# A change to a kernel

A Trainium2 kernel in Tile. Each change is traced through the code before it is run; then its result is given, and at the end why.

## The inputs

From the reference program:

~~~python
D_MODEL = 2048
BATCH = 1
SEQ = 512
DEPTH = 1
DEC_BATCH = 8
DEC_SEQ = 1
PAST_LEN = 4096
PAGE_SIZE = 128
MIX_DIM = D_MODEL
CONV_DIM = MIX_DIM // 2
CONV_GROUPS = 16
CONV_WIDTH = 3
GLA_HEADS = 4
GLA_V_DIM = MIX_DIM - CONV_DIM
GLA_QK_DIM = GLA_V_DIM // 2
GLA_DK = GLA_QK_DIM // GLA_HEADS
GLA_DV = GLA_V_DIM // GLA_HEADS
GATE_RANK = 16
GATE_TAU = 16.0
GLA_CHUNK = 64
D_FF = 5632
EPS = 1e-6
_S1 = CONV_DIM
_S2 = _S1 + CONV_DIM
_S3 = _S2 + CONV_DIM
_S4 = _S3 + GLA_QK_DIM
_S5 = _S4 + GLA_QK_DIM
_S6 = _S5 + GLA_V_DIM
_S7 = _S6 + GLA_V_DIM
IN_COLS = _S7 + GATE_RANK
kernel_name = "hybrid_shortconv_gla_convffn_step"
_drawn_inputs = setup_inputs
def setup_inputs(seed: int = 0) -> dict:
    key = jax.random.key(seed)
    ks = jax.random.split(key, 20)
    nrm = jax.random.normal
    f32 = jnp.float32
    return {
        "x_prompt": nrm(ks[0], (BATCH, SEQ, D_MODEL), f32),
        "x_sample": nrm(ks[1], (DEC_BATCH, DEC_SEQ, D_MODEL), f32),
        "state_conv": nrm(ks[2], (DEPTH, DEC_BATCH, CONV_WIDTH - 1, CONV_DIM), f32),
        "state_gla": 0.5 * nrm(ks[3], (DEPTH, DEC_BATCH, GLA_HEADS, GLA_DK, GLA_DV), f32),
        "state_ffn_conv": nrm(ks[4], (DEPTH, DEC_BATCH, CONV_WIDTH - 1, D_FF), f32),
        "norm_mix_g": 1.0 + 0.02 * nrm(ks[5], (DEPTH, D_MODEL), f32),
        "w_in": nrm(ks[6], (DEPTH, D_MODEL, IN_COLS), f32) * D_MODEL ** -0.5,
        "conv_w": nrm(ks[7], (DEPTH, CONV_WIDTH, CONV_DIM), f32) * CONV_WIDTH ** -0.5,
        "gate_w2": nrm(ks[8], (DEPTH, GATE_RANK, GLA_QK_DIM), f32) * GATE_RANK ** -0.5,
        "gate_b": 0.1 * nrm(ks[9], (DEPTH, GLA_QK_DIM), f32),
        "gla_norm_g": 1.0 + 0.02 * nrm(ks[10], (DEPTH, GLA_V_DIM), f32),
        "w_out": nrm(ks[11], (DEPTH, MIX_DIM, D_MODEL), f32) * MIX_DIM ** -0.5,
        "norm_ffn_g": 1.0 + 0.02 * nrm(ks[12], (DEPTH, D_MODEL), f32),
        "w_up": nrm(ks[13], (DEPTH, D_MODEL, 2 * D_FF), f32) * D_MODEL ** -0.5,
        "ffn_conv_w": nrm(ks[14], (DEPTH, CONV_WIDTH, D_FF), f32) * CONV_WIDTH ** -0.5,
        "ffn_conv_b": 0.02 * nrm(ks[15], (DEPTH, D_FF), f32),
        "w_down": nrm(ks[16], (DEPTH, D_FF, D_MODEL), f32) * D_FF ** -0.5,
        "final_norm_g": 1.0 + 0.02 * nrm(ks[17], (D_MODEL,), f32),
    }
def setup_inputs(seed=0):
    import zlib
    import numpy as np
    out = dict(_drawn_inputs(seed))
    spreads = {}
    factors = {'gla_norm_g': 8.0, 'norm_ffn_g': 2.92, 'ffn_conv_b': 6.702, 'final_norm_g': 2.827}
    for name, (base, spread) in spreads.items():
        noise = np.random.default_rng([zlib.crc32(name.encode()), seed]).standard_normal(out[name].shape)
        drawn = base * np.exp(spread * noise) if base else spread * noise
        out[name] = __import__('jax').numpy.asarray(drawn.astype(out[name].dtype))
    for name, factor in factors.items():
        out[name] = (out[name] * factor).astype(out[name].dtype)
    return out
~~~

## The kernel

This version passes the check below. Parts that the changes do not touch are left out, as marked.

~~~python
from collections import deque
from contextlib import ExitStack
import concourse.bass as bass
import concourse.tile as tile
from concourse import mybir
from concourse.masks import make_identity
from concourse._compat import with_exitstack
F32 = mybir.dt.float32
F32R = mybir.dt.float32r
U8 = mybir.dt.uint8
AF = mybir.ActivationFunctionType
ALU = mybir.AluOpType
PSUM = bass.MemoryType.PSUM
DRAM = bass.MemoryType.DRAM
P = 128
D = 2048
KD = D // P
NP = 512
NS = 8
T = NP + NS
HT = T // 2
NH = 4
DV = 256
RANK = 16
# ... lines 25 to 30 stand in the diff
@with_exitstack
def trunk_kernel(
    ctx: ExitStack, tc: tile.TileContext,
    x_prompt, x_sample, state_conv, state_gla, state_ffn_conv, norm_mix_g, w_in, conv_w,
    gate_w2, gate_b, gla_norm_g, w_out, norm_ffn_g, w_up, ffn_conv_w, ffn_conv_b, w_down,
    final_norm_g,
    y_prompt, y_sample, new_conv_p, new_gla_p, new_ffn_p, new_conv_s, new_gla_s, new_ffn_s,
):
    nc = tc.nc
    x_prompt = x_prompt[0]
    x_sample = x_sample[:, 0, :]
    w_in, w_out, w_up, w_down = w_in[0], w_out[0], w_up[0], w_down[0]
    cp = ctx.enter_context(tc.tile_pool(name="consts", bufs=1))
    wp = ctx.enter_context(tc.tile_pool(name="weights", bufs=3))
    tp = ctx.enter_context(tc.tile_pool(name="tmp", bufs=8))
    dp = ctx.enter_context(tc.tile_pool(name="scratch", bufs=1, space=DRAM))
    pctx = ctx.enter_context(ExitStack())
    mmp = pctx.enter_context(tc.tile_pool(name="mm", bufs=4, space=PSUM))
    class InOrder:
        engines = (nc.tensor.engine, nc.vector.engine, nc.scalar.engine)
        def __init__(self):
            self.count, self.last = len(self.all()), {}
        def all(self):
            return nc.cur_bb.bb.instructions
        def __call__(self):
            new = self.all()[self.count :]
            self.count += len(new)
            for i in new:
                if i.engine not in self.engines:
                    continue
                if i.engine in self.last:
                    tc.add_manual_dep(
                        i, self.last[i.engine],
                        mybir.DependencyInfo(
                            mybir.DependencyClass.NoSync, mybir.DependencyReason.DATA
                        ),
                        reason="in order",
                    )
                self.last[i.engine] = i.name
    def tmp():
        return tp.tile([P, T + 2], F32, tag="t", name="t")
    def two(ap):
        return ap.rearrange("p (a b) -> p a b", a=2)
    def load(w, k0, nk, c0, ncol):
# ... lines 75 to 80 left out
    def parts(raw, nk):
        n = raw.shape[1]
        hi = wp.tile([P, 1024], F32R, tag="hi", name="hi")[:, :n]
        lo = wp.tile([P, 1024], F32R, tag="lo", name="lo")[:, :n]
        nc.scalar.activation(hi, raw, AF.Copy)
        nc.vector.tensor_tensor(lo, raw, hi.bitcast(F32), op=ALU.subtract)
# ... lines 87 to 90 left out
    def piece(*where):
        return parts(*load(*where))
    def split(src, hi, lo, scale=None):
        if scale is None:
            nc.scalar.activation(hi, src, AF.Copy)
            nc.vector.tensor_tensor(lo, src, hi.bitcast(F32), op=ALU.subtract)
        else:
            nc.scalar.activation(hi, src, AF.Copy, scale=scale)
            nc.vector.scalar_tensor_tensor(
                lo, src, scale, hi.bitcast(F32), op0=ALU.mult, op1=ALU.subtract
            )
    def halves(t):
        return t[:, :HT], t[:, HT:T]
    def mm3(outs, lhs, acts, first, last):
        wh, wl = lhs
        xh, xl = acts
        for i, (w, x) in enumerate(((wh, xh), (wh, xl), (wl, xh))):
            for o, xx in zip(outs, x):
                nc.tensor.matmul(o, w, xx, start=first and i == 0, stop=last and i == 2)
    soon, queue = deque(), deque()
    def tick():
        if soon:
            soon.popleft()()
            return
        while queue:
            try:
                next(queue[0])
                return
            except StopIteration:
                queue.popleft()
    def drain():
        while soon or queue:
            tick()
    def new_mm():
        return [mmp.tile([P, 512], F32, tag="mm", name="mm") for _ in range(2)]
    def span(ps, w, acts, k0, pk0, nk, nkt):
        outs = [x[:, :HT] for x in ps]
        for k in range(k0, k0 + nk):
            mm3(outs, (w[0][:, k - pk0, :], w[1][:, k - pk0, :]), acts[k], k == 0, k == nkt - 1)
    def group(w, c0, acts):
        ps = new_mm()
        ws = [piece(w, k0, 8, c0, P) for k0 in (0, 8)]
        for k0 in range(0, KD, 4):
            span(ps, ws[k0 // 8], acts, k0, k0 // 8 * 8, 4, KD)
            tick()
        return ps
    idn = cp.tile([P, P], F32, name="idn")
    make_identity(nc, idn)
    ones = cp.tile([P, P], F32, name="ones")
    nc.vector.memset(ones, 1.0)
    eps_t = cp.tile([P, 1], F32, name="eps_t")
    nc.vector.memset(eps_t, EPS)
    actx = ctx.enter_context(ExitStack())
# ... lines 144 to 151 stand in the diff
            xa.append([(quarter(bigA, f"x{s}{k}"), quarter(b12p, f"x{s}{k}b")) for s in "hl"])
        else:
            xa.append(
                [halves(bigA.tile([P, T], F32R, tag=f"x{s}{k}", name=f"x{s}{k}")) for s in "hl"]
            )
    xT_d = dp.tile([KD, P, T], F32, name="xT_d")
# ... lines 158 to 164 stand in the diff
    stc = cp.tile([P, 8, 16], F32, name="stc")
    stf = cp.tile([P, NF, 16], F32, name="stf")
    R = cp.tile([P, T], F32, name="R")
    glr = cp.tile([P, T], F32, tag="glr", name="glr")[:32, :]
    gmix, gffn, gb, gng, cw = (
        par[:, 0:16], par[:, 16:32], par[:, 32:36], par[:, 36:44], par[:, 44:68]
    )
    fcw, fcb = parf[:, 0 : 3 * NF], parf[:, 3 * NF : 4 * NF]
    def ptt(out, a, b, op):
        nc.gpsimd.tensor_tensor(out, a, b, op=op)
    def newton(r, v, t, eng):
        eng.tensor_tensor(t, r, r, op=ALU.mult)
        eng.tensor_tensor(t, t, v, op=ALU.mult)
        eng.tensor_scalar(t, t, -0.5, 1.5, op0=ALU.mult, op1=ALU.add)
        eng.tensor_tensor(r, r, t, op=ALU.mult)
    def rsqrt(src, n, v, r, t, eng):
        nc.scalar.activation(v, src, AF.Identity, scale=1.0 / n, bias=eps_t)
        nc.scalar.activation(r, v, AF.Ln)
        nc.scalar.activation(r, r, AF.Exp, scale=-0.5)
        newton(r, v, t, eng)
    LEVELS = [64, 32, 16, 8, 4, 2, 1]
    masks = {}
    idn8 = cp.tile([P, P], U8, name="idn8")
    def make_masks(mkp):
        nc.vector.tensor_copy(idn8, idn)
        for s in LEVELS:
            mf = mkp.tile([P, P], F32, tag="mf", name="mf", bufs=2)
# ... lines 192 to 203 left out
            masks[s] = cp.tile([P, P], U8, name=f"mask{s}")
            nc.vector.tensor_copy(masks[s], mf)
    with ExitStack() as es:
        sp = es.enter_context(tc.tile_pool(name="start", bufs=1))
        tpp = es.enter_context(tc.tile_pool(name="startps", bufs=2, space=PSUM))
# ... lines 209 to 246 left out
        for src, n in (
            (norm_ffn_g[0], 16), (gate_b[0], 4), (gla_norm_g[0], 8),
            (conv_w[0].rearrange("w c -> (w c)"), 24),
        ):
# ... lines 251 to 253 left out
        for _ in range(8):
# ... lines 255 to 260 left out
        ps = tps()
        nc.tensor.transpose(ps[:, :16], prow[:16, :], idn[:16, :16])
        nc.vector.tensor_copy(gm, ps[:, :16])
        def x_tile(k):
# ... lines 265 to 270 left out
            st = tmp()
# ... lines 272 to 355 left out
        ps = tps()
# ... lines 357 to 367 left out
        for o, ps, r in zip(halves(glr), glr_ps, halves(R)):
            nc.vector.tensor_tensor(o, ps[:32, :HT], r[:32, :], op=ALU.mult)
        make_masks(sp)
    msp = pctx.enter_context(tc.tile_pool(name="misc", bufs=4, space=PSUM))
    def bank():
        return msp.tile([P, 512], F32, tag="ms", name="ms")
    def evac(ps, out, r=R):
        for o, p, rr in zip(halves(out), ps, halves(r)):
            nc.vector.tensor_tensor(o, p[:, :HT], rr, op=ALU.mult)
    def conv_tap(c, z, w, taps, j, bias=None):
        tap = w[:, 2 * taps + j : 2 * taps + j + 1]
        if bias is None:
            nc.vector.tensor_scalar(c[:, :T], z[:, 2:], tap, None, op0=ALU.mult)
        else:
            nc.scalar.activation(c[:, :T], z[:, 2:], AF.Identity, scale=tap, bias=bias)
    def conv_rest(c, z, w, taps, j, st):
        tap = lambda i: w[:, i * taps + j : i * taps + j + 1]
        for i in (1, 0):
            nc.vector.scalar_tensor_tensor(
                c[:, :NP], z[:, i : i + NP], tap(i), c[:, :NP], op0=ALU.mult, op1=ALU.add
            )
            nc.vector.scalar_tensor_tensor(
                c[:, NP:T], st[:, i::2], tap(i), c[:, NP:T], op0=ALU.mult, op1=ALU.add
            )
    def conv(z, w, taps, j, st):
        c = tmp()
        conv_tap(c, z, w, taps, j)
        conv_rest(c, z, w, taps, j, st)
        return c
    def rsqrt_sums(src):
        pss = []
        for b in range(2):
            pss.append(bank())
            nc.tensor.matmul(
                pss[b][:, :HT], ones, src[:, b * HT : (b + 1) * HT], start=True, stop=True
            )
        return pss
    def rsqrt_rest(pss, n, out):
        v, t = tmp()[:, :T], tmp()[:, :T]
        for ps, vv in zip(pss, halves(v)):
            nc.scalar.activation(vv, ps[:, :HT], AF.Identity, scale=1.0 / n, bias=eps_t)
        nc.scalar.activation(out, v, AF.Ln)
        yield
        nc.scalar.activation(out, out, AF.Exp, scale=-0.5)
        newton(out, v, t, nc.gpsimd)
        yield
    def rsqrt_wide(src, n, out):
        for _ in rsqrt_rest(rsqrt_sums(src), n, out):
            pass
    zp = actx.enter_context(tc.tile_pool(name="zpads", bufs=1, side="right"))
    yt1 = actx.enter_context(tc.tile_pool(name="yt1", bufs=1, side="right"))
    zpad = [zp.tile([P, T + 2], F32, name=f"zpad{i}") for i in range(2)]
    for z in zpad:
        nc.vector.memset(z[:, 0:2], 0.0)
    zcount = [0]
    last = [None]
# ... lines 424 to 430 stand in the diff
        nc.gpsimd.tensor_copy(last[0][:, :, jj], z[:, NP:])
# ... lines 432 to 438 stand in the diff
                flat = zp.tile([110, P], F32, tag="flat", name="flat", bufs=2)
                nc.scalar.activation(flat[: 10 * n, :], ps[: 10 * n, :P], AF.Copy)
                for r in range(10):
                    dst = new_p[0, 0, r] if r < 2 else new_s[0, r - 2, 1]
                    nc.sync.dma_start(
                        dst[c0 : c0 + n * P].rearrange("(j p) -> j p", p=P),
                        flat[r * n : (r + 1) * n, :],
                    )
            soon.append(lambda: None)
            soon.append(out)
    with ExitStack() as mix:
        slots = [None] * KD
        def slot(k):
            return [slots[k].tile([P, T], F32R, tag=f"y{s}{k}", name=f"y{s}{k}") for s in "hl"]
        slots[:4] = [yt1] * 4
        ym = [slot(k) for k in range(4)]
        def conv_tile(j):
            ps = group(w_in, 1024 + j * P, xa)
            cgr = tmp()
            evac(ps, cgr[:, :T])
            ps = group(w_in, 2048 + j * P, xa)
            hr = tmp()
            evac(ps, hr[:, :T])
            z = next_z()
            ptt(z[:, 2:], cgr[:, :T], hr[:, :T], ALU.mult)
            keep_last(z, j, 8, new_conv_p, new_conv_s)
            c = conv(z, cw, 8, j, stc[:, j, :])
            ps = group(w_in, j * P, xa)
            bgr, ya = tmp(), tmp()
            evac(ps, bgr[:, :T])
            nc.vector.tensor_tensor(ya[:, :T], bgr[:, :T], c[:, :T], op=ALU.mult)
            split(ya[:, :T], ym[j][0], ym[j][1])
        with ExitStack() as gl:
            gp = gl.enter_context(tc.tile_pool(name="gla", bufs=1))
            at = gp.tile([P, 4, P], F32, name="at")
            nc.gpsimd.memset(at, 0.0)
            qm = gp.tile([P, NS, 32], F32, name="qm")
            nc.gpsimd.memset(qm, 0.0)
            sel = gp.tile([P, NS], F32, name="sel")
            nc.gpsimd.memset(sel, 0.0)
            for j in range(4):
                nc.gpsimd.affine_select(
                    out=sel, in_=sel, compare_op=ALU.not_equal, fill=1.0,
                    base=-32 * j, pattern=[[-1, NS]], channel_multiplier=1,
# ... lines 483 to 727 left out
        slots[4:] = [yctx.enter_context(tc.tile_pool(name="yt2", bufs=1, side="right"))] * 12
# ... lines 729 to 741 left out
        ya = [[halves(t) for t in y] for y in ym]
        bctx.close()
        ssq = cp.tile([P, T], F32, tag="glr", name="ssq")
        xq = {}
        half = {}
        def quarter_sums(k, t21, t34):
            (b11, b12), (b21, b22) = half[k], half[k + 8]
            (t2, t1), (t3, t4) = halves(t21), halves(t34)
            nc.vector.tensor_tensor(t1, b11, b12, op=ALU.subtract)
            nc.vector.scalar_tensor_tensor(t2, t1, -1.0, b22, op0=ALU.mult, op1=ALU.subtract)
            nc.vector.tensor_tensor(t3, b22, b12, op=ALU.subtract)
            nc.vector.scalar_tensor_tensor(t4, t2, -1.0, b21, op0=ALU.mult, op1=ALU.subtract)
        def projected(m, ps, xt):
            for o, p in zip(halves(xt), ps):
                nc.vector.tensor_tensor(o, p[:, :HT], o, op=ALU.add)
            xg = tmp()[:, :T]
            nc.scalar.activation(xg, xt[:, :T], AF.Copy, scale=gffn[:, m : m + 1])
            half[m] = halves(xg)
            if m < KD // 2:
                q = [quarter(bigA, f"x{s}{m}") for s in "hl"]
                split(xg[:, :HT], *q)
                xq[1, m] = q
            else:
                q = [bigA.tile([P, T], F32R, tag=f"x{s}{m}", name=f"x{s}{m}") for s in "hl"]
                split(xg, *q)
                xq[2, m - 8] = [t[:, :HT] for t in q]
                xq[3, m - 8] = [t[:, HT:] for t in q]
        def kept(m, xt):
            nc.gpsimd.dma_start(x1_d[m], xt[:, :T])
            if m == 0:
                nc.scalar.activation(ssq, xt[:, :T], AF.Square)
            else:
                sq = tmp()
                nc.scalar.activation(sq[:, :T], xt[:, :T], AF.Square)
                ptt(ssq, ssq, sq[:, :T], ALU.add)
        def sums_parts(k, src):
            q = slot(k)
            split(src, *q)
            for j, x in enumerate(zip(*(halves(y) for y in q))):
                xq[(4, 5, 6, 7)[2 * (k // 8) + j], k % 8] = list(x)
        def load_sums(k):
            t = tmp()[:, :T]
            nc.sync.dma_start(t, t_d[k])
            sums_parts(k, t)
        LK = KD // 2 - 1
        for k in range(LK):
            for m in (k, k + 8):
                xt = tmp()
                nc.sync.dma_start(xt[:, :T], xT_d[m])
                projected(m, group(w_out, m * P, ya), xt)
                kept(m, xt)
            t21, t34 = tmp()[:, :T], tmp()[:, :T]
# ... lines 794 to 799 stand in the diff
            nc.sync.dma_start(xt[:, :T], xT_d[m])
        pss = [new_mm() for _ in ms]
        for k0 in range(0, KD, 4):
            raw = wp.tile([P, 1024], F32, tag="raw", name="raw")
            for m, r in zip(ms, (raw[:, :512], raw[:, 512:])):
                nc.sync.dma_start(
                    r.rearrange("p (k c) -> p k c", k=4),
                    w_out[k0 * P : (k0 + 4) * P, m * P : (m + 1) * P].rearrange(
                        "(k p) c -> p k c", p=P
# ... lines 809 to 811 left out
            for k in range(k0, k0 + 4):
                for i, ps in enumerate(pss):
                    span(ps, w, ya, k, k0 - 4 * i, 1, KD)
                if k % 8 < LK:
                    load_sums(k)
            tick()
        for m, ps, xt in zip(ms, pss, xts):
            projected(m, ps, xt)
        for m, xt in zip(ms, xts):
            kept(m, xt)
        t21, t34 = tmp()[:, :T], tmp()[:, :T]
        quarter_sums(LK, t21, t34)
# ... lines 824 to 843 stand in the diff
        src = {
            1: raw[1, 1], 2: raw[1, 2], 3: s, 4: raw[2, 2], 5: s, 6: s, 7: raw[2, 1],
        }
        sums = {
# ... lines 848 to 1045 stand in the diff
                for i, (u0, un) in enumerate(tiles):
                    junk = tmp()
                    nc.scalar.activation(
                        junk[:un, :512], pt[0][i][:un, :], AF.Square,
                        accum_out=sums[:un, i, b : b + 1],
                    )
                    f = fin[:un, i, b * 512 : (b + 1) * 512]
                    nc.vector.tensor_tensor(
                        f, pt[0][i][:un, :], gf[:un, b * 512 : (b + 1) * 512], op=ALU.mult
                    )
# ... lines 1056 to 1072 stand in the diff
            rows(KD - 1)
            var, vv, rs, tn = (
                fp.tile([P, 3], F32, tag=f"fin{i}", name="fin", bufs=2) for i in range(4)
            )
            nc.vector.reduce_sum(var, sums, axis=mybir.AxisListType.X)
            rsqrt(var, D, vv, rs, tn, nc.vector)
            for b in range(4):
                for i, (u0, un) in enumerate(tiles):
                    f = fin[:un, i, b * 512 : (b + 1) * 512]
                    if (b + i) % 2:
                        nc.scalar.activation(f, f, AF.Copy, scale=rs[:un, i : i + 1])
                    else:
                        nc.vector.tensor_scalar(f, f, rs[:un, i : i + 1], None, op0=ALU.mult)
                    dst = y_sample[:, 0, :] if u0 == NP else y_prompt[0, u0 : u0 + un, :]
# ... lines 1087 to 1094 stand in the diff
    "ffn_conv_b", "w_down", "final_norm_g",
]
_OUTS = [
    (1, 512, 2048), (8, 1, 2048), (1, 1, 2, 1024), (1, 1, 4, 128, 256), (1, 1, 2, 5632),
    (1, 8, 2, 1024), (1, 8, 4, 128, 256), (1, 8, 2, 5632),
]
def kernel(**inputs):
    import numpy as _np
    import concourse.bacc as _bacc
    import concourse.tile as _tile
# ... lines 1105 to 1108 left out
    for name in _INS:
        a = _np.ascontiguousarray(inputs[name])
        arrays[f"in_{name}_dram"] = a
        args.append(
            nc.dram_tensor(
                f"in_{name}_dram", a.shape, _mybir.dt.from_np(a.dtype), kind="ExternalInput"
            ).ap()
        )
    for i, shape in enumerate(_OUTS):
        args.append(
            nc.dram_tensor(f"out_{i}_dram", shape, _mybir.dt.float32, kind="ExternalOutput").ap()
# ... lines 1120 to 1124 left out
~~~

## The check

Each version is built for the chip and then run in the instruction-level simulator with its race detector on. The run must end, and the outputs must be finite and agree with the reference within bounds. A version can fail by a data race, a semaphore race, a deadlock, NaN or inf, wrong values, a read of memory that it has not written, or a refusal by the build. The simulator fills memory that was never written with NaN and refuses most reads of bytes that still belong to an earlier tile. Tile gives a tile its slot at its first write; tiles of one tag take their slots in the order in which the code first writes them, while other ready work may be reordered; a deadlock over slots is found when the kernel is built.

## Change 1, to the kernel above

~~~diff
--- before.py
+++ after.py
@@ -25,6 +25,7 @@
 FF = 5632
 NF = FF // P
 CH = 4
+NCD = 5
 EPS = 1e-6
 QSCALE = 128 ** -0.5
 TAU = 16.0
@@ -144,8 +145,9 @@
     bigA = actx.enter_context(tc.tile_pool(name="bigA", bufs=1, side="right"))
     bctx = ctx.enter_context(ExitStack())
     b12p = bctx.enter_context(tc.tile_pool(name="b12", bufs=1))
-    def quarter(pool, tag):
-        return pool.tile([P, HT], F32R, tag=tag, name=tag)
+    QW = NP // 2 + NS
+    def quarter(pool, tag, w=HT):
+        return pool.tile([P, QW], F32R, tag=tag, name=tag)[:, :w]
     xa = []
     for k in range(KD):
         if k < KD // 2:
@@ -158,7 +160,6 @@
     x1_d = dp.tile([KD, P, T], F32, name="x1_d")
     o_d = dp.tile([NH * 2, P, T], F32, name="o_d")
     t_d = dp.tile([KD, P, T], F32, name="t_d")
-    h_d = dp.tile([NF, P, T], F32, name="h_d")
     v_d = dp.tile([NH, NS, DV], F32, name="v_d")
     par = cp.tile([P, 68], F32, name="par")
     parf = cp.tile([P, 176], F32, name="parf")
@@ -424,7 +425,7 @@
     def next_z():
         zcount[0] += 1
         return zpad[zcount[0] % 2]
-    def keep_last(z, j, n, new_p, new_s):
+    def keep_last(z, j, n, new_p, new_s, get=bank):
         jj = j % n
         if jj == 0:
             last[0] = zp.tile([P, 10, n], F32, tag=f"last{n}", name="last", bufs=2)
@@ -432,7 +433,7 @@
         if jj == n - 1:
             lt, c0 = last[0], (j - n + 1) * P
             def out():
-                ps = bank()
+                ps = get()
                 nc.tensor.transpose(
                     ps[: 10 * n, :P], lt.rearrange("p r j -> p (r j)"), idn
                 )
@@ -794,6 +795,9 @@
             quarter_sums(k, t21, t34)
             nc.gpsimd.dma_start(t_d[k], t21)
             nc.gpsimd.dma_start(t_d[k + 8], t34)
+        x = ya[0][0][0]
+        for ps in [bank() for _ in range(4)]:
+            nc.tensor.matmul(ps[:, :HT], x[:, :P], x, start=True, stop=True)
         ms = (LK, LK + 8)
         xts = [tmp() for _ in ms]
         for m, xt in zip(ms, xts):
@@ -824,20 +828,29 @@
         sums_parts(LK, t21)
         sums_parts(LK + 8, t34)
     wx = ctx.enter_context(ExitStack())
-    wxp = wx.enter_context(tc.tile_pool(name="sums", bufs=3))
+    wxp = wx.enter_context(tc.tile_pool(name="sums", bufs=2))
     for dst, src in ((new_conv_s, state_conv), (new_ffn_s, state_ffn_conv)):
         nc.gpsimd.dma_start(dst[0, :, 0, :], src[0, :, 1, :])
-    def weights(t):
+    ORDER = (1, 5, 6, 2, 7, 3, 4)
+    INPUT = {1: 1, 2: 2, 3: 3, 4: 7, 5: 5, 6: 4, 7: 6}
+    PLACE = {6: 0, 5: 1, 7: 2, 4: 3, 2: 4, 3: 5, 1: 6}
+    NG = KD // 4
+    def up_source(t, m, k):
+        c0 = (m - 1) * FF + t * P
+        return w_up[(k - 1) * 1024 : k * 1024, c0 : c0 + P].rearrange("(k p) c -> p k c", p=P)
+    def down_source(c, g, m, k):
+        c0 = (4 * g + 2 * (m - 1)) * P
+        return w_down[8 * c * P : 8 * (c + 1) * P, c0 : c0 + 2 * P].rearrange(
+            "(i t p) c -> t p i c", t=2, p=P
+        )[k - 1]
+    def weights(source, *where):
         raw, s = {}, wxp.tile([P, 1024], F32, tag="s", name="s", bufs=1)
         for m, k in ((1, 1), (2, 1), (2, 2), (1, 2)):
             w = (wp if m == 1 else wxp).tile(
                 [P, 1024], F32, tag="raw", name="raw", bufs=m + 2
             )
-            c0 = (m - 1) * FF + t * P
-            nc.sync.dma_start(
-                w.rearrange("p (k c) -> p k c", k=8),
-                w_up[(k - 1) * 1024 : k * 1024, c0 : c0 + P].rearrange("(k p) c -> p k c", p=P),
-            )
+            src = source(*where, m, k)
+            nc.sync.dma_start(w.rearrange("p (k c) -> p k c", k=src.shape[1]), src)
             raw[m, k] = w
         def plus(out, x, y):
             return lambda: nc.vector.tensor_tensor(out, x, y, op=ALU.add)
@@ -848,198 +861,327 @@
             5: plus(s, raw[2, 2], raw[2, 1]), 6: plus(s, s, raw[1, 1]),
             7: plus(raw[2, 1], raw[2, 1], raw[1, 1]), 3: plus(s, s, raw[1, 2]),
         }
-        return src, sums
-    INPUT = {1: 1, 2: 2, 3: 3, 4: 7, 5: 5, 6: 4, 7: 6}
-    def up_stage():
-        order = [(t, r) for t in range(NF) for r in ((1, 5, 6, 2, 7, 4, 3) if t else
-                                                     (1, 2, 5, 6, 4, 7, 3))]
-        state, his, los = {}, {}, {}
-        def begin(t):
-            src, sums = weights(t)
-            state[t] = dict(src=src, sums=sums, used=set())
-        def hi_of(i):
-            t, r = order[i]
-            hi = wp.tile([P, 1024], F32R, tag="hi", name="hi")
-            nc.scalar.activation(hi, state[t]["src"][r], AF.Copy)
-            his[i] = hi
-        def lo_of(i):
-            t, r = order[i]
-            lo = wp.tile([P, 1024], F32R, tag="lo", name="lo")
-            nc.vector.tensor_tensor(
-                lo, state[t]["src"][r], his[i].bitcast(F32), op=ALU.subtract
+        return dict(src=src, sums=sums, bank={}, used=set())
+    order = [("up", (t,), r) for t in range(NF) for r in (ORDER if t else (1, 2, 5, 6, 4, 7, 3))]
+    NU = len(order)
+    order += [("down", (c, g), r) for c in range(NCD) for g in range(NG) for r in ORDER]
+    groups = list(dict.fromkeys((kind, at) for kind, at, _ in order))
+    state, his, los = {}, {}, {}
+    def begin(n):
+        kind, at = groups[n]
+        state[at] = weights(up_source if kind == "up" else down_source, *at)
+    def prepare(i):
+        def sum_next():
+            if i + 1 < len(order):
+                _, at, r = order[i + 1]
+                if r in state[at]["sums"]:
+                    state[at]["sums"][r]()
+        if i >= len(order):
+            return
+        in_place = i + 1 < len(order) and order[i + 1][2] == 6
+        _, at, r = order[i]
+        src = state[at]["src"][r]
+        his[i] = wp.tile([P, 1024], F32R, tag="hi", name="hi")
+        nc.scalar.activation(his[i], src, AF.Copy)
+        if not in_place:
+            sum_next()
+        los[i] = wp.tile([P, 1024], F32R, tag="lo", name="lo")
+        nc.vector.tensor_tensor(los[i], src, his[i].bitcast(F32), op=ALU.subtract)
+        if in_place:
+            sum_next()
+    def minus(out, ps, x):
+        nc.vector.scalar_tensor_tensor(out, ps, -1.0, x, op0=ALU.mult, op1=ALU.subtract)
+    def add(out, x, y):
+        nc.vector.tensor_tensor(out, x, y, op=ALU.add)
+    BANK = {1: "a", 6: "a", 7: "a", 4: "a", 5: "c", 2: "e", 3: "f"}
+    BANK0 = {1: "a", 2: "e", 5: "c", 3: "c", 6: "b", 7: "b", 4: "d"}
+    def mm_bank():
+        return mmp.tile([P, 512], F32, tag="mm", name="mm")
+    def up_product(i):
+        _, (t,), r = order[i]
+        st = state[t,]
+        b = (BANK if t else BANK0)[r]
+        if b not in st["bank"]:
+            st["bank"][b] = (mm_bank if t or b in "bcd" else bank)()[:, :HT]
+        wh, wl = (x.rearrange("p (k c) -> p k c", k=8) for x in (his.pop(i), los.pop(i)))
+        for k in range(8):
+            xh, xl = xq[INPUT[r], k]
+            for j, (w, x) in enumerate(((wh, xh), (wh, xl), (wl, xh))):
+                nc.tensor.matmul(
+                    st["bank"][b], w[:, k, :], x, start=b not in st["used"] and k == 0 and j == 0,
+                    stop=k == 7 and j == 2, skip_group_check=True,
+                )
+        st["used"].add(b)
+    def copied(st, b):
+        st["bank"][b] = bank()[:, :HT]
+        st["used"].add(b)
+        nc.scalar.activation(st["bank"][b], st["bank"]["a"], AF.Copy)
+    def up_finish(i):
+        _, (t,), r = order[i]
+        st = state[t,]
+        bk = st["bank"]
+        if r == 1:
+            st["z"] = next_z()
+        z1, z2 = st["z"][:, 2 : 2 + HT], st["z"][:, 2 + HT : 2 + T]
+        if r == 7:
+            st["v"] = tmp()
+            v1, v2 = halves(st["v"][:, :T])
+        if not t:
+            if r == 1:
+                st["c"] = tmp()[:, :HT]
+                nc.scalar.activation(st["c"], bk["a"], AF.Copy)
+            elif r == 2:
+                add(z1, bk["e"], st["c"])
+            elif r == 6:
+                st["u"] = halves(tmp()[:, :T])
+                add(st["u"][0], bk["b"], st["c"])
+            elif r == 7:
+                u3 = st["u"][1]
+                add(u3, bk["b"], st["c"])
+                minus(v2, bk["c"], u3)
+                minus(v1, bk["d"], u3)
+            elif r == 3:
+                add(z2, bk["c"], st["u"][0])
+        elif r == 1:
+            copied(st, "e")
+        elif r == 6:
+            copied(st, "f")
+        elif r == 5:
+            st["c"] = tmp()[:, :HT]
+            nc.scalar.activation(st["c"], bk["c"], AF.Copy)
+        elif r == 2:
+            nc.vector.tensor_tensor(z1, bk["e"], R[:, :HT], op=ALU.mult)
+        elif r == 7:
+            minus(v2, bk["a"], st["c"])
+        elif r == 3:
+            add(z2, bk["f"], st["c"])
+            nc.vector.tensor_tensor(z2, z2, R[:, HT:], op=ALU.mult)
+            keep_last(st["z"], t, 11, new_ffn_p, new_ffn_s, mm_bank)
+        elif r == 4:
+            nc.scalar.activation(st["v"][:, :HT], bk["a"], AF.Copy, scale=-1.0)
+    def stored(src, dst):
+        n = src.shape[1]
+        hi = wxp.tile([P, T], F32R, tag="fh", name="fh")[:, :n]
+        lo = src.bitcast(F32R)
+        split(src, hi, lo)
+        for d, x in zip(dst, (hi, lo)):
+            if len(d.shape) == 3:
+                x = two(x)
+                d = d.rearrange("f p c -> p f c")
+            nc.gpsimd.dma_start(d, x)
+    def gate(t):
+        st = state.pop((t,))
+        z, v = st["z"], st["v"]
+        if not t:
+            nc.vector.tensor_tensor(z[:, 2 : 2 + T], z[:, 2 : 2 + T], R, op=ALU.mult)
+            keep_last(z, t, 11, new_ffn_p, new_ffn_s, mm_bank)
+        c = tmp()
+        conv_tap(c, z, fcw, NF, t, fcb[:, t : t + 1])
+        conv_rest(c, z, fcw, NF, t, stf[:, t, :])
+        yield 1
+        s = tmp()
+        nc.scalar.activation(s[:, :T], c[:, :T], AF.Silu)
+        ptt(s[:, :T], s[:, :T], R, ALU.mult)
+        yield 3
+        h = tmp()[:, :T]
+        nc.vector.tensor_tensor(h, v[:, :T], s[:, :T], op=ALU.mult)
+        yield 4
+        if t >= NF - CH:
+            stored(h, hl_d[t - NF + CH])
+            return
+        if t % 2 == 0:
+            even[t] = h
+            return
+        he, dst = even.pop(t - 1), f_d[t // 8]
+        i = t // 2 % 4
+        t21, t34 = tmp()[:, :T], tmp()[:, :T]
+        (b11, b12), (b21, b22), (t2, t1), (t3, t4) = map(halves, (he, h, t21, t34))
+        nc.vector.tensor_tensor(t1, b11, b12, op=ALU.subtract)
+        minus(t2, t1, b22)
+        nc.vector.tensor_tensor(t3, b22, b12, op=ALU.subtract)
+        minus(t4, t2, b21)
+        yield 8
+        stored(b11, [dst[6, x, i] for x in range(2)])
+        yield 10
+        stored(t21, [dst[0:2, x, i] for x in range(2)])
+        yield 11
+        stored(t34, [dst[2:4, x, i] for x in range(2)])
+        stored(h, [dst[4:6, x, i] for x in range(2)])
+    f_d = [dp.tile([7, 2, 4, P, HT], F32R, name=f"f_d{c}") for c in range(NCD)]
+    hl_d = [[dp.tile([P, T], F32R, name=f"h{s}_d{t}") for s in "hl"] for t in range(CH)]
+    even = {}
+    def two_banks(name):
+        return dnp[0].tile([P, 1024], F32, tag=name, name=name)
+    def inner(ps):
+        return ps.rearrange("p (m c) -> p m c", m=2)[:, :, :HT]
+    def load_form(c, j):
+        home = (7 * c + j) % 8
+        parts_ = []
+        for x in range(2):
+            tiles = []
+            for q in range(2):
+                t = slots[2 * home + q].tile(
+                    [P, T], F32R, tag=f"y{'hl'[x]}{2 * home + q}", name="form"
+                )
+                nc.gpsimd.dma_start(
+                    two(t), f_d[c][PLACE[ORDER[j]], x, 2 * q : 2 * q + 2].rearrange("i p c -> p i c")
+                )
+                tiles += halves(t)
+            parts_.append(tiles)
+        xd[c, ORDER[j]] = list(zip(*parts_))
+    def load_residual(g):
+        for q in range(4):
+            m, b = 4 * g + 2 * (q // 2), q % 2
+            n = 4 * g + q
+            acc[g, q] = bigA.tile([P, T], F32, tag=f"x{'hl'[n % 2]}{8 + n // 2}", name="acc")
+            nc.gpsimd.dma_start(
+                two(acc[g, q]),
+                x1_d[m : m + 2, :, b * HT : (b + 1) * HT].rearrange("m p c -> p m c"),
             )
-            los[i] = lo
-        def sum_of(i):
-            t, r = order[i]
-            if r in state[t]["sums"]:
-                state[t]["sums"][r]()
-        def prepare(i):
-            if i < len(order):
-                hi_of(i)
-            in_place = i + 1 < len(order) and order[i + 1][1] == 6
-            if i + 1 < len(order) and not in_place:
-                sum_of(i + 1)
-            if i < len(order):
-                lo_of(i)
-            if in_place:
-                sum_of(i + 1)
-        def product(i):
-            t, r = order[i]
-            st = state[t]
-            if r == 1:
-                own, other = ("abc", "d") if t else ("bcd", "ae")
-                st["banks"] = {
-                    b: mmp.tile([P, 512], F32, tag="mm", name="mm")[:, :HT] for b in own
-                }
-                st["banks"].update({b: bank()[:, :HT] for b in other})
-                st["z"], st["v"] = next_z(), tmp()
-                au = wxp.tile([P, 3, HT], F32, tag="au", name="au", bufs=1)
-                st["au"] = [au[:, j, :] for j in range(3)]
-            b = {1: "a", 2: "a" if t else "e", 6: "b", 7: "b", 5: "c", 3: "c", 4: "d"}[r]
-            ps = st["banks"][b]
-            wh, wl = (x.rearrange("p (k c) -> p k c", k=8) for x in (his.pop(i), los.pop(i)))
-            for k in range(8):
-                xh, xl = xq[INPUT[r], k]
+    def load_last():
+        for i in range(CH):
+            for b, (t0, n) in enumerate(PARTS):
+                q = []
+                for x in range(2):
+                    t = quarter(bigA, f"x{'hl'[x]}{2 * i + b}", QW)[:, :n]
+                    nc.gpsimd.dma_start(t, hl_d[i][x][:, t0 : t0 + n])
+                    q.append([t])
+                hs[b].append(q)
+    PARTS = [(256, 264), (0, 256)]
+    hs = [[], []]
+    xd, acc, h5, dnp = {}, {}, {}, []
+    def down_product(i):
+        _, (c, g), r = order[i]
+        st = state[c, g]
+        b = BANK[r]
+        if b not in st["bank"]:
+            st["bank"][b] = two_banks("xy"[(g + (b == "c")) % 2])
+        ps = inner(st["bank"][b])
+        wh, wl = (x.rearrange("p (k c) -> p k c", k=4) for x in (his.pop(i), los.pop(i)))
+        for k in range(4):
+            xh, xl = xd[c, r][k]
+            for m in range(2):
                 for j, (w, x) in enumerate(((wh, xh), (wh, xl), (wl, xh))):
                     nc.tensor.matmul(
-                        ps, w[:, k, :], x, start=b not in st["used"] and k == 0 and j == 0,
-                        stop=k == 7 and j == 2, skip_group_check=True,
-                    )
+                        ps[:, m, :], w[:, k, m * P : (m + 1) * P], x,
+                        start=b not in st["used"] and k == 0 and j == 0,
+                        stop=k == 3 and j == 2, skip_group_check=True,
+                    )
+        st["used"].add(b)
+    def down_finish(i):
+        _, (c, g), r = order[i]
+        st = state[c, g]
+        bk = st["bank"]
+        def onto(q, b, op=ALU.add):
+            a = two(acc[g, q])
+            nc.vector.tensor_tensor(a, a, inner(bk[b]), op=op)
+        if r in (1, 6):
+            b = "e" if r == 1 else "f"
+            bk[b] = seeded.pop(b) if b in seeded else two_banks(b)
             st["used"].add(b)
-        def minus(out, ps, x):
-            nc.vector.scalar_tensor_tensor(out, ps, -1.0, x, op0=ALU.mult, op1=ALU.subtract)
-        def finish(i):
-            t, r = order[i]
-            st = state[t]
-            a, u2, u3 = st["au"]
-            bk = st["banks"]
-            z1, z2 = st["z"][:, 2 : 2 + HT], st["z"][:, 2 + HT : 2 + T]
-            v1, v2 = halves(st["v"][:, :T])
-            if r == 6:
-                nc.vector.tensor_tensor(u2, bk["b"], a, op=ALU.add)
-            if r == 2 and t:
-                nc.vector.tensor_tensor(z1, bk["a"], R[:, :HT], op=ALU.mult)
-            if r == 2 and not t:
-                nc.vector.tensor_tensor(z1, bk["e"], a, op=ALU.add)
-            if r == 7:
-                nc.vector.tensor_tensor(u3, bk["b"], a, op=ALU.add)
-                minus(v2, bk["c"], u3)
-            if r == (4 if t else 7):
-                minus(v1, bk["d"], u3)
-            if r == 3:
-                nc.vector.tensor_tensor(z2, bk["c"], u2, op=ALU.add)
-            if r == 3 and t:
-                nc.vector.tensor_tensor(z2, z2, R[:, HT:], op=ALU.mult)
-                keep_last(st["z"], t, 11, new_ffn_p, new_ffn_s)
-        def gate(t):
-            z, v = state[t]["z"], state[t]["v"]
-            if not t:
-                nc.vector.tensor_tensor(z[:, 2 : 2 + T], z[:, 2 : 2 + T], R, op=ALU.mult)
-                keep_last(z, t, 11, new_ffn_p, new_ffn_s)
-            c = tmp()
-            conv_tap(c, z, fcw, NF, t, fcb[:, t : t + 1])
-            yield
-            conv_rest(c, z, fcw, NF, t, stf[:, t, :])
-            yield
-            s = tmp()
-            nc.scalar.activation(s[:, :T], c[:, :T], AF.Silu)
-            ptt(s[:, :T], s[:, :T], R, ALU.mult)
-            yield
-            h = tmp()
-            nc.vector.tensor_tensor(h[:, :T], v[:, :T], s[:, :T], op=ALU.mult)
-            nc.gpsimd.dma_start(h_d[t], h[:, :T])
-            state.pop(t)
-            yield
-        in_order = InOrder()
-        begin(0)
-        prepare(0)
-        prepare(1)
-        tail = None
-        for i, (t, r) in enumerate(order):
-            j = i % 7
-            if j == 0 and t + 1 < NF:
-                begin(t + 1)
-            if i:
-                finish(i - 1)
-            product(i)
-            prepare(i + 2)
-            if j == 1:
-                nc.scalar.activation(state[t]["au"][0], state[t]["banks"]["a"], AF.Copy)
-            if j == 0 and t:
-                tail = gate(t - 1)
-            if tail and 1 <= j <= 4:
-                next(tail)
-            tick()
-            if i == 2:
-                factors = rsqrt_rest(rsqrt_sums(ssq), D, R)
-            if i in (3, 4):
-                next(factors)
-            if t == NF - 1:
-                if j == 3:
-                    hs0 = [load_h(k, nc.gpsimd) for k in range(CD)]
-                for q in {4: hs0[:3], 5: hs0[3:5], 6: hs0[5:]}.get(j, ()) if j > 3 else ():
-                    split_h(q)
-            in_order()
-        finish(len(order) - 1)
-        for _ in gate(NF - 1):
-            pass
-        return hs0
-    CD = 8
-    def load_h(t, eng=nc.sync):
-        if t < NF - CH:
-            q = slot(t % KD)
-        else:
-            q = [hp_.tile([P, T], F32R, tag=f"h{s}", name=f"h{s}") for s in "hl"]
-        eng.dma_start(q[1].bitcast(F32), h_d[t])
-        return q
-    def split_h(q):
-        split(q[1].bitcast(F32), *q)
-    def h_tile(t):
-        q = load_h(t)
-        split_h(q)
-        return q
-    hs0 = up_stage()
-    drain()
-    wx.close()
-    acc = [
-        bigA.tile([P, T], F32, tag=f"x{s}{m}", name=f"acc{s}{m}")
-        for m in range(KD // 2, KD) for s in "hl"
-    ]
-    hp_ = ctx.enter_context(tc.tile_pool(name="h", bufs=CH))
-    NCD = (NF - CH) // CD
-    for c in range(NCD):
-        hs = hs0 if c == 0 else [h_tile(c * CD + i) for i in range(CD)]
-        hs = [[halves(x) for x in q] for q in hs]
-        for m in range(KD):
-            w = piece(w_down, c * CD, CD, m * P, P)
-            ps = new_mm()
-            span(ps, w, hs, 0, 0, CD, CD)
+            nc.scalar.activation(inner(bk[b]), inner(bk["a"]), AF.Copy)
+        elif r == 5:
             if c == 0:
-                x1 = tmp()
-                nc.sync.dma_start(x1[:, :T], x1_d[m])
-                prev = x1[:, :T]
+                pool, tag, w = ((cp, "glr", T), (cp, "R", T), (zp, "zpad0", T + 2),
+                                (zp, "zpad1", T + 2))[g]
+                h5[g] = pool.tile([P, w], F32, tag=tag, name="h5")[:, :T]
+                nc.scalar.activation(two(h5[g]), inner(bk["c"]), AF.Copy)
             else:
-                prev = acc[m]
-            for o, p, x in zip(halves(acc[m]), ps, halves(prev)):
-                nc.vector.tensor_tensor(o, p[:, :HT], x, op=ALU.add)
-    hs = [h_tile(NCD * CD + i) for i in range(CH)]
-    drain()
+                nc.vector.tensor_tensor(two(h5[g]), two(h5[g]), inner(bk["c"]), op=ALU.add)
+            if c == NCD - 1:
+                ptt(acc[g, 1], acc[g, 1], h5[g], ALU.add)
+                ptt(acc[g, 3], acc[g, 3], h5[g], ALU.subtract)
+        elif r == 2:
+            onto(0, "e")
+        elif r == 7:
+            onto(3, "a", ALU.subtract)
+        elif r == 3:
+            onto(1, "f")
+        elif r == 4:
+            onto(2, "a", ALU.subtract)
+    in_order = InOrder()
+    begin(0)
+    prepare(0)
+    prepare(1)
+    steps, seeded = [], {}
+    for i, (kind, at, r) in enumerate(order):
+        j, n = i % 7, i // 7
+        if j == 0 and n + 1 < len(groups):
+            begin(n + 1)
+        if i:
+            (up_finish if i <= NU else down_finish)(i - 1)
+        if i == NU:
+            pctx.close()
+            dnp.append(pctx.enter_context(tc.tile_pool(name="down", bufs=1, space=PSUM)))
+            for b in "ef":
+                seeded[b] = two_banks(b)
+                for m in range(2):
+                    x = xd[0, 1][0][0]
+                    nc.tensor.matmul(
+                        inner(seeded[b])[:, m, :], x[:, :P], x, start=True, stop=True
+                    )
+        (up_product if kind == "up" else down_product)(i)
+        prepare(i + 2)
+        if 1 <= n <= NF and j == 0:
+            steps.append([gate(n - 1), i, 0])
+        for s in list(steps):
+            while s and s[1] + s[2] <= i:
+                s[2] = next(s[0], None)
+                if s[2] is None:
+                    steps.remove(s)
+                    s = None
+        tick()
+        if i == 2:
+            factors = rsqrt_rest(rsqrt_sums(ssq), D, R)
+        if i in (3, 4):
+            next(factors)
+        if kind == "up" and n == NF - 1:
+            if j == 4:
+                for x in range(4):
+                    load_form(0, x)
+            if j == 6:
+                drain()
+        if kind == "down":
+            c, g = at
+            if c == 0 and j == 0:
+                if g == 0:
+                    load_residual(0)
+                    for x in (4, 5, 6):
+                        load_form(0, x)
+            if c == 0 and j == 3 and g + 1 < NG:
+                load_residual(g + 1)
+            if c + 1 < NCD:
+                if g == 1 and j == 1:
+                    load_form(c + 1, 0)
+                if g == NG - 1 and j >= 1:
+                    load_form(c + 1, j)
+            elif g == 0 and j == 1:
+                load_last()
+        in_order()
+    down_finish(len(order) - 1)
+    in_order()
+    assert not steps and not even
+    pctx.close()
+    mmp = pctx.enter_context(tc.tile_pool(name="mm", bufs=4, space=PSUM))
+    msp = pctx.enter_context(tc.tile_pool(name="misc", bufs=4, space=PSUM))
     yctx.close()
     fp = ctx.enter_context(tc.tile_pool(name="fin", bufs=1, side="right"))
     gf = fp.tile([P, D], F32, name="gf")
     nc.gpsimd.dma_start(gf, final_norm_g.partition_broadcast(P))
-    def half(t0, tiles):
-        n = sum(x[1] for x in tiles)
+    def half(b, tiles):
+        t0, n = PARTS[b]
         fin = fp.tile([P, len(tiles), D], F32, name="y")
         sums = fp.tile([P, 3, 4], F32, tag="sums", name="sums", bufs=2)
         nc.vector.memset(sums, 1.0)
-        pt = [None]
+        pt, outs = [None], {}
         def rows(m):
             if m % 4 == 0:
                 pt[0] = [bank() for _ in tiles]
+            out = outs.pop(m)
             for i, (u0, un) in enumerate(tiles):
                 nc.tensor.transpose(
-                    pt[0][i][:un, (m % 4) * P : (m % 4 + 1) * P], acc[m][:, u0 : u0 + un], idn
+                    pt[0][i][:un, (m % 4) * P : (m % 4 + 1) * P],
+                    out[:, u0 - t0 : u0 - t0 + un], idn,
                 )
             if m % 4 == 3:
                 b = m // 4
@@ -1056,17 +1198,21 @@
         for m2 in range(0, KD, 2):
             wh, wl = piece(w_down, NF - CH, CH, m2 * P, 2 * P)
             for m in (m2, m2 + 1):
-                ps = mmp.tile([P, 512], F32, tag="mm", name="mm")
+                ps = mm_bank()
                 co = (m - m2) * P
                 for i in range(CH):
                     mm3(
                         [ps[:, :n]], (wh[:, i, co : co + P], wl[:, i, co : co + P]),
-                        [[x[:, t0 : t0 + n]] for x in hs[i]], i == 0, i == CH - 1,
+                        hs[b][i], i == 0, i == CH - 1,
                     )
                     if i == 1:
                         tick()
-                a = acc[m][:, t0 : t0 + n]
-                nc.vector.tensor_tensor(a, ps[:, :n], a, op=ALU.add)
+                outs[m] = tmp()
+                q = 2 * (m % 4 // 2)
+                for u0, u1 in ((t0, min(t0 + n, HT)), (HT, t0 + n)):
+                    if u0 < u1:
+                        a = two(acc[m // 4, q + (u0 >= HT)])[:, m % 2, u0 % HT :][:, : u1 - u0]
+                        add(outs[m][:, u0 - t0 : u1 - t0], ps[:, u0 - t0 : u1 - t0], a)
                 if m:
                     rows(m - 1)
         def finish():
@@ -1087,8 +1233,8 @@
                     eng = nc.sync if (b + i) % 2 else nc.scalar
                     eng.dma_start(dst[:, b * 512 : (b + 1) * 512], f)
         return finish
-    soon.append(half(256, [(256, P), (384, P), (512, NS)]))
-    half(0, [(0, P), (P, P)])()
+    soon.append(half(0, [(256, P), (384, P), (512, NS)]))
+    half(1, [(0, P), (P, P)])()
 _INS = [
     "x_prompt", "x_sample", "state_conv", "state_gla", "state_ffn_conv", "norm_mix_g", "w_in",
     "conv_w", "gate_w2", "gate_b", "gla_norm_g", "w_out", "norm_ffn_g", "w_up", "ffn_conv_w",
~~~

### Trace

1. Hunks in order.
- `NCD = 5` is added.
- `quarter` allocates `[P, QW]` (264 columns) and slices it.
- `h_d` goes.
- `keep_last` takes `get`.
- Four seed matmuls write `bank()` tiles.
- `wxp` loses `au` and gains `fh` (2 bufs).
- `weights` takes a source function.
- One `order` list covers up (44x7) and down (5x4x7).
- Up banks: t=0 uses `BANK0`, later t use `BANK` with ScalarE copies as seeds.
- `gate` writes `f_d` and `hl_d`.
- Down uses PSUM tags x, y, e, f of `[P,1024]`, `acc[g,q]` in `bigA`, and `h5` in tags glr, R, zpad0, zpad1.
- The last stage uses `PARTS`, `outs` and `hs[b]`.

2. SBUF at the up stage, with 32-byte padding.
- Right side: `bigA` 16x1056 + 16x2080 = 50176. zp is 2x2112 + 640 + 896 + 1024 = 6784. y slots are 32x2080 = 66560. Sum 123520.
- Left side: printed `cp` tiles 512+512+32+288+704+512+2816+2080+2080+128+896 = 10560. `wp` is 9x4096 = 36864. `tp` is 8x2112 = 16896. `wxp` is 16384+4096+2x2080 = 24640. Sum 88960.
- Total is 212480 against about 212,800 (about 208 KiB), so it fits by about 300 bytes on the printed tiles. A `cp` tile in the omitted lines could use some of that. 1040 bytes already padded to 1056, so `QW` costs nothing; `wxp` grew by 1040 or less.

3. Up arithmetic, t≥1, order 1,5,6,2,7,3,4.
- Bank a holds P1, copied to e. Then P1+P6 is copied to f.
- e + P2 gives z1. After P7, `minus(v2, bk["a"], st["c"])` gives -(P1+P6+P7)-P5.
- f+P3+P5 gives z2. After P4, v1 = -(a).
- The removed code gives the same four: u3 = P1+P6+P7, v1 = -d-u3, z2 = P5+P3+u2.
- For t=0, c holds P5 when r=7 is finished, since 3 comes last, and d is filled before 7. Both agree.

4. In-place weight sums. s is raw22+raw21 for 5, then +raw11 for 6 after lo of 5 (`in_place`), then +raw12 for 3 while 7 is prepared. s for 6 was read by then. raw21 += raw11 comes while 2 is prepared, after 5's sum. The new s is first written in `prepare` of r=1, after the old group's last s reader. Correct.

5. Is adding onto ScalarE data sound? The Trainium skill's PSUM page says ScalarE writes leave the written bits alone, so a matmul without start adds only where the bit is set.
- In down, e and f are separate two-bank tags. Each gets `start=True` matmuls over both m halves of HT columns. No other tag shares them, and the bits stay set.
- In up, the seeds touch `bank()` tiles over `:HT`. Later misc uses are t=0's a and e and `rsqrt_sums`, all `:HT` with start, which end with those bits set. The FFN transposes move to `mm_bank`, so they cannot clear misc bits.
- Open point: the seed tiles have no reader, so all four slots are covered only if the pool rotates freed slots. Printed lines do not settle that. Unseen queue items could also use `bank()` after the seeds, but 56 ticks precede them and `ya` needs the GLA results.

6. PSUM slots.
- Up t≥1 takes a and c from four mm slots plus a transpose, and e and f from four misc slots.
- `drain()` at t=43, j=6 runs after `keep_last` of r=3, which finishes in that same iteration. At i=NU, `up_finish` of r=4 precedes `pctx.close()`.
- Down uses four tags of two banks, 8 in all. g=0: a in x, c in y. g=1: a in y (c was read in `down_finish` of 5), c in x (a was read by the finish of 4). g=3 to the next c's g=0 alternates likewise. No cycle.

7. Temporary ring of 8 under `InOrder`. Odd gate at offset 0:
- +3 has he, v, s, h live.
- +4 adds t21, t34.
- +5 adds the next v, while `st["c"]` is still live until +6.
- +8 has he, h, t21, t34, v, c, s: seven.
- +10 has h, t21, t34, v, s, `st["c"]`, and the new h: seven.
Below eight, and the older gate steps first in `steps`.

8. Blocks stored. `t21` halves are (t2,t1) at places 0,1. `t34` gives t3,t4 at 2,3. h gives b21,b22 at 4,5. b11 is at 6. `PLACE` maps 6 to t2, 5 to t1, 7 to t3, 4 to t4, 2 to b21, 3 to b22, 1 to b11. The up `INPUT` mapping is identical in meaning. `f_d[t // 8]`, i = t//2%4: t=1 gives i=0, t=39 gives c=4, i=3.
`down_source` with "(i t p) c -> t p i c" picks parity k-1, four tiles of 256 columns, matching the view `k=4`. The DMAs are on GpSimd, where f32r casts are allowed. Each of the 40 paired tiles is written before its load; `hl_d` is written by gates 40 to 43, the last at NU+4, and read at c=4.

9. Slot reuse.
- `load_form(0,0..3)` takes y slots 0 to 7, holding xq 4 and 5, whose last products of t=43 are j=2 and j=1; the loads are coded at j=4.
- Homes 4 to 6 (slots 8 to 13) wait for down. c=1, j=0 takes home 7, last holding xq 6,7.
- At g=3, j loads home j-1 for c=1, whose form was used by product j-1. c=2: j=0 takes home 6, c=0's last form, finished. c=2, j=1 takes home 7, c=1's form 0. Good.
- `acc` tags x8 to x15 held xq 2 and 3; both are done by the end of up.
- `load_last` uses the x0 to x7 tags in the last c.

10. Does `h5` overwrite live data? R is last read by gate(43) at NU+1. `h5[1]` is written from about NU+9. The zpads are finished at NU for g=2,3, and `ssq` long before. Bare names must act as tags, which the separately live masks and zpads in one-buffer pools also show.

11. Down results. q0 += e (P1+P2). q1 += f and +h5. q2 -= a (P1+P6+P7+P4). q3 -= a and -h5, where h5 sums P5 over c. Signs match step 3. `ptt` runs on SBUF tiles of equal shape; every PSUM operand is on VectorE or ScalarE, one PSUM input per instruction.

12. Last stage. PARTS[0] = (256,264): spans (256,260) from q, columns 256 to 259, and (260,520) from q+1, columns 0 to 259. PARTS[1]: (0,256) only. `outs[m]` covers exactly n columns, and `rows` subtracts t0. `hs[b][i]` is [[hi],[lo]], which `mm3` unpacks. `mm_bank` sees the reopened `mmp`.

13. Weighing. Arithmetic, slots and PSUM closures all agree. The riskiest access is matmul r=2 onto ScalarE's copy in a misc bank, closed by the four `start=True` seeds provided slots rotate; otherwise values would be wrong. Tight space is second. The forecast is a pass.

Verdict before the run: it passes the check (chance of passing: 76 in 100).

### Result

The version passed the check.

## Why change 1 passed

A near version deadlocked:

~~~text
DeadlockException: Deadlock detected!
Tile acc_20589 (needed by I-20590, InstDMACopy from kernel.py::1035) is waiting for a slot of tag 'xh8' of pool 'bigA' (bufs=1); all of that tag's slots are held by xh8_7615.
Tile acc_20591 (needed by I-20592, InstDMACopy from kernel.py::1035) is waiting for a slot of tag 'xl8' of pool 'bigA' (bufs=1); all of that tag's slots are held by xl8_7616.
Tile acc_20593 (needed by I-20594, InstDMACopy from kernel.py::1035) is waiting for a slot of tag 'xh9' of pool 'bigA' (bufs=1); all of that tag's slots are held by xh9_7871.
[cut]
~~~

From that version to this one:

~~~diff
--- before.py
+++ after.py
@@ -922,5 +922,5 @@
         bk = st["bank"]
         if r == 1:
-            st["z"], st["c"] = next_z(), tmp()[:, :HT]
+            st["z"] = next_z()
         z1, z2 = st["z"][:, 2 : 2 + HT], st["z"][:, 2 + HT : 2 + T]
         if r == 7:
@@ -929,4 +929,5 @@
         if not t:
             if r == 1:
+                st["c"] = tmp()[:, :HT]
                 nc.scalar.activation(st["c"], bk["a"], AF.Copy)
             elif r == 2:
@@ -947,4 +948,5 @@
             copied(st, "f")
         elif r == 5:
+            st["c"] = tmp()[:, :HT]
             nc.scalar.activation(st["c"], bk["c"], AF.Copy)
         elif r == 2:
@@ -1122,12 +1124,11 @@
         prepare(i + 2)
         if 1 <= n <= NF and j == 0:
-            steps.append([gate(n - 1), i])
+            steps.append([gate(n - 1), i, 0])
         for s in list(steps):
-            while s[1] <= i:
-                d = next(s[0], None)
-                if d is None:
+            while s and s[1] + s[2] <= i:
+                s[2] = next(s[0], None)
+                if s[2] is None:
                     steps.remove(s)
-                    break
-                s[1] = i - i % 7 + d if d < 7 else i - i % 7 + d
+                    s = None
         tick()
         if i == 2:
~~~

The change could most easily have broken in the eight-slot `tmp()` ring. An odd gate holds `h`, `t21` and `t34` until its late `stored` calls. `while s and s[1] + s[2] <= i` measures each yield from the gate's own start, so those calls fall at offsets 8, 10 and 11.

The near version used `s[1] = i - i % 7 + d`, rebased at every resume. At offset 8 it gives 7 + 10 = 17, and at 17 it gives 14 + 11 = 25. At offset 24 nine tiles are wanted: the old `h` and `t34`, the newer pair's `h`, `t21` and `t34`, the gate's `v` and `s`, `st["c"]`, and its new `h`. The old pair is freed only by splits coded at 25, and `InOrder` puts their VectorE half behind the multiply that writes the new `h`. That is a cycle.

The cut message names only the `acc` loads waiting for `xh8` and its fellows. Likely those tags stay held because the up products behind the cycle never finish. Moving `st["c"]` changes nothing, since a slot is given at the first write. The deciding rule comes from the code and Tile's stated slot rule.

The trace in hindsight. The forecast was right. Step 7 decided it: it walks the ring with the stores at 8, 10 and 11 and stays below eight. One item there is false: "+3 has he, v, s, h live" omits `st["c"]`, written at +2 and live until +6, so five tiles are live. The peak of seven stands.

Step 2's total recounts to 212480 bytes, and the pass shows the space sufficed. Step 5 rested on a guess about slot rotation; the pass settles that the values agree in the simulator, not the written bits on a chip. Step 10 inferred that bare names act as tags, which the pass supports.

To carry over. When a change defers a generator's steps over a shared tile ring, compute each resume index from the expression, including resumes past one period, and count the tiles live at the worst index against the slots, with any forced engine order.
